# A change to a kernel

A Trainium2 kernel in Tile. Each change is traced through the code before it is run; then its result is given, and at the end why.

## The inputs

From the reference program:

~~~python
D_MODEL = 1024
BATCH = 1
SEQ = 256
DEPTH = 2
GRID_W = 64
CTX_LEN = 256
N_BRANCH = 3
BRANCH_WIDTH = D_MODEL // 2
RET_HEADS = 4
RET_HEAD_DIM = BRANCH_WIDTH // RET_HEADS
RET_WIDTH = RET_HEADS * RET_HEAD_DIM
RET_CHUNK = 128
LRU_WIDTH = BRANCH_WIDTH
LRU_BLOCKS = 8
LRU_BLOCK = LRU_WIDTH // LRU_BLOCKS
LRU_CONV = 4
LRU_CONV_PAD_LEFT = 1
LRU_C = 8.0
ATT_HEAD_DIM = 64
ATT_Q_HEADS = BRANCH_WIDTH // ATT_HEAD_DIM
ATT_KV_HEADS = 2
ATT_GROUP = ATT_Q_HEADS // ATT_KV_HEADS
ATT_WIDTH = ATT_Q_HEADS * ATT_HEAD_DIM
ATT_KV_WIDTH = ATT_KV_HEADS * ATT_HEAD_DIM
Q_BLOCK = 128
ROPE_THETA = 10000.0
D_FF = 256 * ((8 * D_MODEL // 3 + 255) // 256)
MACARON_WEIGHT = 0.5
N_SUB = 3
NORM_EPS = 1e-6
IN_SIZES = (RET_WIDTH, RET_WIDTH, RET_WIDTH, RET_WIDTH, LRU_WIDTH, LRU_WIDTH,
            ATT_WIDTH, ATT_KV_WIDTH, ATT_KV_WIDTH, N_BRANCH * D_MODEL)
D_IN = sum(IN_SIZES)
kernel_name = 'hybrid_retention_rglru_gqa_prefix_dit'
~~~

The reference program's inputs, by name, type and shape:

~~~text
x: float32 [1, 256, 1024]
c: float32 [1, 1024]
ctx: float32 [1, 256, 1024]
c_ctx: float32 [1024]
w_mod: float32 [2, 1024, 9216]
b_mod: float32 [2, 9216]
norm_g: float32 [2, 3, 1024]
ffn_w_in: float32 [2, 2, 1024, 5632]
ffn_w_out: float32 [2, 2, 2816, 1024]
w_in: float32 [2, 1024, 6912]
ret_decay_logit: float32 [2, 2, 4]
ret_norm_g: float32 [2, 512]
lru_conv_w: float32 [2, 4, 512]
lru_conv_b: float32 [2, 512]
lru_w_a: float32 [2, 2, 8, 64, 64]
lru_b_a: float32 [2, 2, 512]
lru_w_x: float32 [2, 2, 8, 64, 64]
lru_b_x: float32 [2, 2, 512]
lru_lambda: float32 [2, 2, 512]
attn_q_norm_g: float32 [2, 64]
attn_k_norm_g: float32 [2, 64]
w_branch: float32 [2, 3, 512, 1024]
w_out: float32 [2, 1024, 1024]
final_norm_g: float32 [1024]
~~~

## The kernel

This version passes the check below. Parts that the changes do not touch are left out, as marked.

~~~python
import math
from contextlib import ExitStack
import concourse.bass as bass
import concourse.tile as tile
from concourse import mybir
from concourse._compat import with_exitstack
F32 = mybir.dt.float32
F32R = mybir.dt.float32r
I32 = mybir.dt.int32
AF = mybir.ActivationFunctionType
ALU = mybir.AluOpType
AX = mybir.AxisListType
PSUM = bass.MemoryType.PSUM
P = 128
D = 1024
KD = D // P
SEQ = 256
CTX = 256
TOK = SEQ + CTX
DEPTH = 2
D_FF = 2816
KF = D_FF // P
RW = 512
EPS = 1e-6
C_RQ, C_RK, C_RV, C_RG = 0, 512, 1024, 1536
C_LX, C_LZ, C_AQ, C_AK, C_GT = 2048, 2560, 3072, 3584, 3840
K_SCALE = float(128 ** -0.5)
A_SCALE = 0.125
GELU_C = 0.044715
GELU_K = math.sqrt(2.0 / math.pi)
DW = 384
SW = 224
MA, MB = 4, 13
NA, NB = 2, 4
LAG = 3
TH = 72
JS, NF = 10, 2
RL, RM, RA = (0.8, 0.8), (0.8, 0.8), (1.33, 2.4)
_PLAIN = ["ret_decay_logit", "ret_norm_g", "attn_q_norm_g", "attn_k_norm_g", "final_norm_g"]
class Cols:
    def __init__(self, t, lo):
        self.t, self.lo = t, lo
    def __getitem__(self, key):
        c = key[-1]
        return self.t[(*key[:-1], slice(c.start - self.lo, (TOK if c.stop is None else c.stop) - self.lo))]
class Net:
    def __init__(self, ctx, tc, a, out):
        self.tc, self.nc, self.a, self.out = tc, tc.nc, a, out
        self.hold = []
        pool = lambda name, **k: ctx.enter_context(tc.tile_pool(name=name, bufs=1, **k))
        self.cp = pool("const")
        self.xp = pool("resid")
        self.wp = pool("weights")
        self.bp = pool("big")
        self.tp = pool("temps")
        self.sp = pool("small")
        self.ps = pool("psum", space=PSUM)
    def big(self, name, dt=F32, shape=None):
        return self.bp.tile(shape or [P, 4, 512], dt, tag="b8", name=name, bufs=11)
    def pair(self, name, lo, dt=F32):
        if lo:
            t = self.big(name, dt, [P, 2, 4, TOK - lo])
            return [Cols(t[:, i], lo) for i in range(2)]
        return [self.big(f"{name}{i}", dt) for i in range(2)]
    def tmp(self, name, shape=None, dt=F32):
        return self.tp.tile(shape or [P, 512], dt, tag="t2", name=name, bufs=9)
    def tiny(self, name, shape, dt=F32):
        return self.sp.tile(shape, dt, tag="ti", name=name, bufs=18)
    def mm_ps(self, name, shape=None):
        return self.ps.tile(shape or [P, 512], F32, tag="mm", name=name, bufs=4)
    def mx_ps(self, name, shape=None):
        return self.ps.tile(shape or [P, 512], F32, tag="mx", name=name, bufs=3)
    def sm_ps(self, name, shape=None):
        return self.ps.tile(shape or [P, 512], F32, tag="sm", name=name, bufs=1)
    def after_hold(self):
        es = ExitStack()
        for ins in self.hold:
            es.enter_context(self.tc.issue_after(ins))
        return es
    def wload(self, src, k0, nk, early=False):
        nc = self.nc
        n = src.shape[2]
        raw = self.wp.tile([P, 1024], F32, tag="raw", name="raw", bufs=4)
        if early:
            whl = self.big("whl", F32R, [P, 2, 1024])
            wh, wl = whl[:, 0], whl[:, 1]
        else:
            wh = self.wp.tile([P, 1024], F32R, tag="wh", name="wh", bufs=3)
            wl = self.wp.tile([P, 1024], F32R, tag="wl", name="wl", bufs=3)
        nc.sync.dma_start(raw[:, :nk * n], src[:, k0:k0 + nk].rearrange("p k n -> p (k n)"))
        with self.after_hold():
            nc.scalar.copy(wh[:, :nk * n], raw[:, :nk * n])
            nc.vector.tensor_tensor(wl[:, :nk * n], raw[:, :nk * n],
                                    wh[:, :nk * n].bitcast(F32), op=ALU.subtract)
        v = lambda t: t[:, :nk * n].rearrange("p (k n) -> p k n", k=nk)
        return v(wh), v(wl)
    def ffn_in(self, l, f, c):
        return self.a["ffn_in"][l, f, c]
    def gate_w(self, l, n, d):
        return self.a["w_in128"][l, 8 + n * KD + d]
    def mm3(self, out, ah, al, bh, bl, first, last):
        mm = self.nc.tensor.matmul
        mm(out, lhsT=ah, rhs=bh, start=first, stop=False)
        mm(out, lhsT=ah, rhs=bl, start=False, stop=False)
        mm(out, lhsT=al, rhs=bh, start=False, stop=last)
    def split(self, hi, lo, src):
        self.nc.scalar.copy(hi, src)
        self.nc.vector.tensor_tensor(lo, src, hi.bitcast(F32), op=ALU.subtract)
# ... lines 109 to 124 left out
    def softplus(self, out, v, n):
        nc = self.nc
        ts, tt, stt = nc.vector.tensor_scalar, nc.vector.tensor_tensor, nc.vector.scalar_tensor_tensor
        mk = lambda nm, dt=F32: self.sp.tile([P, n], dt, tag="spt", name=nm, bufs=10)
# ... lines 129 to 156 left out
    def constants(self):
        nc, a, cp = self.nc, self.a, self.cp
        cst = cp.tile([P, P + SW + DW], F32, name="cst")
        nc.scalar.dma_start(cst[:, 0:P + SW], a["k_const"][:, 0:P + SW])
        self.ident, self.sel, self.dist = cst[:, 0:P], cst[:, P:P + SW], cst[:, P + SW:]
        self.ones = cp.tile([P, P], F32, name="ones")
        nc.vector.memset(self.ones, 1.0)
        self.tiny_b = cp.tile([P, 1], F32, name="tiny_b")
        nc.vector.memset(self.tiny_b, 2.0 ** -100)
    def cond(self):
        nc, a = self.nc, self.a
        c = self.cp.tile([P, 16], F32, name="cc")
        nc.sync.dma_start(c, a["cc"])
        th = self.tiny("cth", [P, 16])
        nc.scalar.activation(th, c, AF.Tanh, scale=0.5)
        nc.vector.scalar_tensor_tensor(th, th, 1.0, c, op0=ALU.add, op1=ALU.mult)
        self.s_col = self.cp.tile([P, 2, KD], F32, name="s_col")
        nc.vector.tensor_scalar(self.s_col, th.rearrange("p (v k) -> p v k", v=2), 0.5, None, op0=ALU.mult)
        self.s_mod = self.cp.tile([P, KD, 32], F32, name="s_mod")
        nc.vector.memset(self.s_mod, 0.0)
        nc.vector.tensor_copy(self.s_mod[:, :, 0:2], self.s_col.rearrange("p v k -> p k v"))
    def load_x(self):
        nc, a = self.nc, self.a
        self.x = [self.xp.tile([P, TOK], F32, tag=f"x{d}", name=f"x{d}") for d in range(KD)]
        st = {}
        def load(d):
            nc.sync.dma_start(self.x[d], a["xT"][d])
        return st, load, lambda d: self.sumsq(d, st, 0, TOK)
    def mod_params(self, l, dma):
        t = self.cp.tile([P, 96], F32, tag="modp", name="modp", bufs=2)
        dma(t, self.a["modp"][l])
        return t[:, 0:72], t[:, 72:96]
    def layer_params(self, l):
# ... lines 190 to 193 left out
        t2 = cp.tile([P, 44], F32, tag="lrup", name="lrup", bufs=2)
        dma(t2, a["lrup"][l])
        self.lru_p = t2
        hb = cp.tile([P, 16], F32, tag="lruh", name="lruh", bufs=2)
        nc.vector.tensor_scalar(hb, t2[:, 20:36], 0.5, None, op0=ALU.mult)
        self.lru_hb = hb
        v = cp.tile([P, 16], F32, tag="spv", name="spv", bufs=2)
        z = cp.tile([P, 8], F32, tag="spz", name="spz", bufs=2)
# ... lines 202 to 204 left out
        spo = cp.tile([P, 16], F32, tag="spo", name="spo", bufs=2)
        self.softplus(spo, v, 16)
        f = cp.tile([P, 36], F32, tag="spf", name="spf", bufs=2)
# ... lines 208 to 211 left out
        g = cp.tile([P, 128], F32, tag="qkg", name="qkg", bufs=1)
# ... lines 213 to 217 left out
        tb = cp.tile([P, 2, 2, 2, 64], F32, tag="attb", name="attb", bufs=1)
# ... lines 219 to 228 left out
    def mod_out(self, part, s, q, n, src, bmod, ng, coef):
        nc = self.nc
        c = s * 24 + part * 8 + q
        bias = bmod[:, c:c + n].unsqueeze(2).broadcast_to([P, n, 2])
        o = self.cp.tile([P, n, 2], F32, tag=f"mod{part}{n}", name="mod_o", bufs=4 if n == 2 else 3)
        nc.vector.tensor_tensor(o, src, bias, op=ALU.add)
        if part == 1:
            g = ng[:, s * 8 + q:s * 8 + q + n].unsqueeze(2).broadcast_to([P, n, 2])
            nc.vector.scalar_tensor_tensor(o, o, 1.0, g, op0=ALU.add, op1=ALU.mult)
        elif part == 2:
            nc.vector.tensor_scalar(o, o, coef, None, op0=ALU.mult)
        return o
    def mod_first(self, part, i):
        nc = self.nc
        pr = self.mx_ps("modrow", [P, 256])
        w = self.a["w_mod256"][part * 4 + i]
        step = 2 if part else (4 if i == 1 else 8)
        for q in range(4):
            if 2 * q % step == 0:
                raw = (self.big("mraw", F32, [P, 8, 256]) if step == 8 else
                       self.wp.tile([P, 4, 256], F32, tag="raw", name="mraw", bufs=4) if step == 4 else
                       self.xp.tile([P, 2, 256], F32, tag=f"h{'hl'[q % 2]}{2 * i + q // 2}", name="mraw"))
                nc.sync.dma_start(raw, w[:, 2 * q:2 * q + step])
            for k in range(2):
                g = 2 * (q % 2) + k
                nc.tensor.matmul(pr[32 * g:32 * g + 32, :], lhsT=self.s_mod[:, 2 * q + k, :], rhs=raw[:, 2 * q % step + k],
                                 start=q < 2, stop=q >= 2, tile_position=(0, 32 * g))
        return pr
    def mod_first_out(self, part, i, pr, bmod, ng, tab):
        nc = self.nc
        row = self.tmp("mrow", [P, 256])
        nc.scalar.copy(row, pr)
        pt = self.sm_ps("modt", [P, 2, 4, 32])
        for j in range(2):
            nc.tensor.transpose(pt[:, j].rearrange("p g c -> p (g c)"), row[:, j * P:(j + 1) * P], self.ident)
        m = self.tiny("modm", [P, 2, 2])
        nc.vector.tensor_reduce(m, pt[:, :, :, 0:2].rearrange("p j g v -> p j v g"), AX.X, ALU.add)
        o = self.mod_out(part, 0, 2 * i, 2, m, bmod, ng, 1.0)
        for j in range(2):
            tab["BA"[part]][2 * i + j] = o[:, j]
        return o
    def start(self, bm, ng, tab):
        nc = self.nc
        mm = nc.tensor.matmul
        with self.tc.manual_schedule(engines={e.engine for e in (nc.tensor, nc.sync)}):
            st, load, square = self.load_x()
            prs, xa, ws = {}, [], []
            bs = self.cp.tile([P, KD, 4], F32R, name="bs")
            hold = []
            def products(part, i):
                prs[part, i] = self.mod_first(part, i)
            def scale(i):
                self.mod_first_out(1, i, prs[1, i], bm, ng, tab)
                t = self.big("xa", F32R, [P, 2, 2, TOK])
                xa.extend([t[:, 0], t[:, 1]])
                for d in (2 * i, 2 * i + 1):
                    for c, v in self.halves(0):
                        A, x = tab["A"][d][:, v:v + 1], self.x[d][:, c:c + 256]
                        hi, lo = (xa[d][:, e, c:c + 256] for e in range(2))
                        nc.scalar.activation(hi, x, AF.Copy, scale=A)
                        nc.vector.scalar_tensor_tensor(lo, x, A, hi.bitcast(F32), op0=ALU.mult, op1=ALU.subtract)
            def shift(i):
                for c, v in self.halves(0):
                    for d in (2 * i, 2 * i + 1):
                        hold[:] = self.modulate(d, r[:, c:c + 256], tab, c, v)
            def weights(i):
                ws.append(self.wload(self.a["ffn_first"], 2 * i, 2, early=True))
            def blocks(i, js):
                for j in js:
                    for k in range(2):
                        w = [t[:, k, j * P:(j + 1) * P] for t in ws[i]]
                        x = xa[2 * i + k]
                        self.mm3(ps[j], w[0], w[1], x[:, 0], x[:, 1], i + k == 0, i + k == 4)
            def fifth(i):
                for k in (2 * i, 2 * i + 1):
                    self.mm3(pb, wb[0][:, k], wb[1][:, k], self.hh[k], self.hl[k], k == 0, k == KD - 1)
            def table(i):
                o = self.mod_first_out(0, i, prs[0, i], bm, ng, tab)
                k = slice(2 * i, 2 * i + 2)
                self.split(bs[:, k, 0:2], bs[:, k, 2:4], o)
            warm = self.tmp("warm")
            nc.vector.memset(warm, 0.0)
            def busy(n):
                pw = self.mx_ps("warm")
                for _ in range(n):
                    mm(pw, lhsT=warm[:, 0:P].bitcast(F32R), rhs=warm.bitcast(F32R), start=True, stop=True)
            busy(10)
            products(1, 0)
            load(0)
            load(1)
            weights(0)
            scale(0)
            busy(8)
            ps = [self.mm_ps("pa") for _ in range(4)]
            for i in range(1, 4):
                blocks(i - 1, (0,))
                products(1, i)
                load(2 * i)
                load(2 * i + 1)
                weights(i)
                blocks(i - 1, (1, 2))
                for d in (2 * i - 2, 2 * i - 1):
                    square(d)
                scale(i)
                if i == 3:
                    self.h_tiles()
                    products(0, 0)
                blocks(i - 1, (3,))
            for d in (6, 7):
                square(d)
            blocks(3, (0,))
            products(0, 1)
            ms = self.token_ms(st, 0, 4)
            blocks(3, (1,))
            products(0, 2)
            wb = self.wload(self.ffn_in(0, 0, KF), 0, KD)
            table(0)
            r = self.tmp("rs")
            nc.scalar.copy(r, self.rstd_bcast(ms))
            table(1)
            products(0, 3)
            blocks(3, (2,))
            shift(0)
            table(2)
            shift(1)
            blocks(3, (3,))
            table(3)
            pb = self.mx_ps("pb")
            shift(2)
            shift(3)
            fifth(0)
            fifth(1)
            fifth(2)
            pt = self.mx_ps("beta", [4, 512])
            for k in range(KD):
                for e in range(2):
                    mm(pt, lhsT=bs[:, k], rhs=ws[k // 2][e][:, k % 2], start=k + e == 0, stop=k + e == KD)
            row = self.tmp("brow", [4, 512])
            nc.scalar.copy(row, pt)
            fifth(3)
            pt = self.sm_ps("betat", [P, 4, 2, 2])
            for j in range(4):
                nc.tensor.transpose(pt[:, j].rearrange("p e v -> p (e v)"), row[:, j * P:(j + 1) * P],
                                    self.ident[0:4, 0:4])
        beta = self.tiny("beta", [P, 4, 2])
        nc.vector.tensor_reduce(beta, pt.rearrange("p j e v -> p j v e"), AX.X, ALU.add)
        ths = []
        for j in range(4):
            th = self.tmp("th")
            nc.vector.tensor_tensor(th, ps[j], r, op=ALU.mult)
            for c, v in self.halves(0):
                nc.scalar.activation(th[:, c:c + 256], th[:, c:c + 256], AF.Silu, bias=beta[:, j, v:v + 1])
            ths.append(th)
        self.hold = hold
        return ths, pb
    def mod(self, l, s, coef, bmod, ng, parts=(0, 1, 2), tab=None):
        tab = tab or {n: [None] * KD for n in "ABG"}
        b0, nb = 2 * parts[0], 2 * len(parts)
        box = {}
        def step(b, j):
            nc = self.nc
            if not box:
                box["S"] = self.cp.tile([P, 2, 96], F32, tag="modS", name="modS", bufs=1)
            if j == 0:
                box["acc"] = [self.tmp(f"macc{v}") for v in range(2)]
            raw = self.wp.tile([P, 2, 512], F32, tag="raw", name="mraw", bufs=4)
            nc.sync.dma_start(raw, self.a["w_mod512"][l, s * 6 + b, :, 2 * j:2 * j + 2])
            for k in range(2):
                for v in range(2):
                    sc, acc = self.s_col[:, v, 2 * j + k:2 * j + k + 1], box["acc"][v]
                    if j + k == 0:
                        nc.vector.tensor_scalar(acc, raw[:, k], sc, None, op0=ALU.mult)
                    else:
                        nc.vector.scalar_tensor_tensor(acc, raw[:, k], sc, acc, op0=ALU.mult, op1=ALU.add)
            if j < 3:
                return
            for v in range(2):
                t = self.tmp("mtr")
                nc.vector.transpose(t, box["acc"][v])
                nc.vector.tensor_reduce(box["S"][:, v, 16 * (b - b0):16 * (b - b0) + 16],
                                        t.rearrange("p (b i) -> p b i", i=32), AX.X, ALU.add)
            if b < b0 + nb - 1:
                return
            n = 4 * nb
            mp = self.sm_ps("modp", [P, 2, n])
            S = box["S"][:, :, 0:16 * nb].rearrange("p v (t m) -> p v t m", m=4)
            for m in range(4):
                nc.tensor.matmul(mp, lhsT=self.sel[:, 96 - 32 * m:224 - 32 * m], rhs=S[:, :, :, m],
                                 start=m == 0, stop=m == 3)
            for i, part in enumerate(parts):
                o = self.mod_out(part, s, 0, 8, mp[:, :, 8 * i:8 * i + 8].rearrange("p v t -> p t v"), bmod, ng, coef)
                for d in range(KD):
                    tab["BAG"[part]][d] = o[:, d]
                tab["BAG"[part] + "t"] = o
        return tab, [lambda b=b, j=j: step(b, j) for b in range(b0, b0 + nb) for j in range(4)]
    def pump(self, n=1):
        with self.after_hold():
            for _ in range(min(n, len(self.bg))):
                self.bg.pop(0)()
    def drain(self, tab):
        while self.bg and not all(all(t is not None for t in tab[n]) for n in "ABG"):
            self.pump()
    def halves(self, lo):
        return [(c, 1 - i) for i, c in enumerate((0, CTX)) if c >= lo]
    def sumsq(self, d, st, c0, c1):
        nc = self.nc
        sq = st["sq"][d] if d in st.setdefault("sq", {}) else self.tmp("sq")
        st["sq"][d] = sq
        if d == 0:
            st["acc"] = sq
        nc.scalar.activation(sq[:, c0:c1], self.x[d][:, c0:c1], AF.Square)
        if 0 < d < KD - 1:
            nc.vector.tensor_tensor(st["acc"][:, c0:c1], st["acc"][:, c0:c1], sq[:, c0:c1], op=ALU.add)
        if d == KD - 1:
            st["last"] = sq
    def update(self, d, ps, tab, c0, c1, st, nlo):
        G = tab["G"][d]
        for c, v in self.halves(0):
            if c0 <= c < c1:
                self.nc.vector.scalar_tensor_tensor(
                    self.x[d][:, c:c + 256], ps[:, c:c + 256], G[:, v:v + 1], self.x[d][:, c:c + 256],
                    op0=ALU.mult, op1=ALU.add)
        if st is not None:
            self.sumsq(d, st, max(c0, nlo), c1)
    def rstd_bcast(self, v):
        nc = self.nc
        n = v.shape[1]
        y = self.rsqrt(v, [P, n])
        dg = self.tmp("dg", [P, n, P])
        for t in range(n):
            nc.vector.tensor_scalar(dg[:, t], self.ident, y[:, t:t + 1], None, op0=ALU.mult)
        r = self.mx_ps("rb", [P, n * P])
        mm = nc.tensor.matmul(r, lhsT=self.ones, rhs=dg.rearrange("p t n -> p (t n)"), start=True, stop=True)
        self.last_pe = mm.ins
        return r
    def token_ms(self, st, c, nt=2):
        nc = self.nc
        sp = self.sm_ps("ssq", [P, nt])
        for t in range(nt):
            for n in ("acc", "last"):
                mm = nc.tensor.matmul(sp[:, t:t + 1], lhsT=st[n][:, c + t * P:c + (t + 1) * P],
                                      rhs=self.ones[:, 0:1], start=n == "acc", stop=n == "last")
        self.last_pe = mm.ins
        v = self.tiny("rv", [P, nt])
        nc.vector.tensor_scalar(v, sp, 1.0 / D, EPS, op0=ALU.mult, op1=ALU.add)
        return v
    def h_tiles(self):
        self.hh = [self.xp.tile([P, TOK], F32R, tag=f"hh{d}", name=f"hh{d}") for d in range(KD)]
        self.hl = [self.xp.tile([P, TOK], F32R, tag=f"hl{d}", name=f"hl{d}") for d in range(KD)]
    def modulate(self, d, r, tab, c, v):
        nc = self.nc
        sl = slice(c, c + 256)
        A, B = (tab[n][d][:, v:v + 1] for n in "AB")
        h1, h2 = self.hh[d][:, sl], self.hl[d][:, sl]
        if d % 2 == 0:
            self.hn = self.tmp("hn", [P, 2, 256])
        t = self.hn[:, d % 2]
        nc.vector.scalar_tensor_tensor(t, self.x[d][:, sl], A, r, op0=ALU.mult, op1=ALU.mult)
        i1 = nc.scalar.activation(h1, t, AF.Identity, bias=B)
        i2 = nc.vector.scalar_tensor_tensor(h2, t, B, h1.bitcast(F32), op0=ALU.add, op1=ALU.subtract)
        return [i1.ins, i2.ins]
    def finish(self, tiles, tab, lo, st, nxt):
        nlo = nxt["lo"] if nxt else CTX
        if nxt:
            self.drain(nxt["tab"])
            self.h_tiles()
        ps = {d: self.mm_ps("pl") for d, _ in tiles}
        marks = []
        for c, v in self.halves(lo):
            n = 0
            for d, mms in tiles:
                for mm in mms(ps[d], c, c + 256):
                    with ExitStack() as es:
                        for at, ins in marks:
                            if n >= at:
                                es.enter_context(self.tc.issue_after(ins))
                        mm()
                    n += 1
                self.update(d, ps[d], tab, c, c + 256, st, nlo)
# ... lines 508 to 513 left out
    def ahead_tiles(self, nxt):
        self.drain(nxt["tab"])
        self.xs = []
        for i in range(0, 2 * KD, 6):
            n = min(6, 2 * KD - i)
            t = self.big("xs", F32R, [P, n, TOK - CTX + 2])
            self.xs += [t[:, k] for k in range(n)]
            self.split(t[:, 0::2, 0:2], t[:, 1::2, 0:2], nxt["tab"]["Bt"][:, i // 2:(i + n) // 2])
    def scale_ahead(self, d, nxt):
        A = nxt["tab"]["A"][d][:, 0:1]
        hi, lo = (self.xs[2 * d + i][:, 2:] for i in range(2))
        x = self.x[d][:, CTX:]
        self.nc.scalar.activation(hi, x, AF.Copy, scale=A)
        self.nc.vector.scalar_tensor_tensor(lo, x, A, hi.bitcast(F32), op0=ALU.mult, op1=ALU.subtract)
    def finish_ahead(self, tiles, tab, lo, st, nxt):
        nc = self.nc
        self.h_tiles()
        with self.tc.manual_schedule(engines={nc.tensor.engine}):
# ... lines 532 to 537 left out
            pss = [self.mm_ps(name) for _, name in self.pre]
            def blocks(ks):
                for k in ks:
                    for ((wh, wl), _), ps in zip(self.pre, pss):
                        self.mm3(ps[:, CTX - 2:], wh[:, k], wl[:, k], self.xs[2 * k], self.xs[2 * k + 1],
                                 k == 0, k == KD - 1)
# ... lines 544 to 554 left out
    def preload(self, items):
        self.pre = [(self.wload(src, 0, KD, early=True), name) for src, name in items]
    def proj_first(self, lo):
        pss = [self.mm_ps(name) for _, name in self.pre]
        mm = self.nc.tensor.matmul
        for sl in [slice(c, c + 256) for c, _ in self.halves(lo)]:
            for i in range(2):
                for ((wh, wl), _), ps in zip(self.pre, pss):
                    for k in range(KD):
                        if i:
                            mm(ps[:, sl], lhsT=wh[:, k], rhs=self.hl[k][:, sl], start=False, stop=k == KD - 1)
                            continue
                        for w in (wh, wl):
                            mm(ps[:, sl], lhsT=w[:, k], rhs=self.hh[k][:, sl], start=k == 0 and w is wh, stop=False)
        return pss
    def proj(self, src, lo, name, bank=None):
        wh, wl = self.wload(src, 0, KD)
        ps = (bank or self.mm_ps)(name)
        for k in range(KD):
            self.mm3(ps[:, lo:], wh[:, k], wl[:, k], self.hh[k][:, lo:], self.hl[k][:, lo:], k == 0, k == KD - 1)
        return ps
    def proj_tok(self, src, ts, name):
        n = src.shape[2]
        nk = 1024 // n
        ps = {t: self.mm_ps(name, [P, n]) for t in ts}
        mm = self.nc.tensor.matmul
        for k0 in range(0, KD, nk):
            wh, wl = self.wload(src, k0, nk)
            for k in range(nk):
                kk = k0 + k
                for t in ts:
                    sl = slice(t * P, (t + 1) * P)
                    mm(ps[t], lhsT=self.hh[kk][:, sl], rhs=wh[:, k], start=kk == 0, stop=False)
                    mm(ps[t], lhsT=self.hh[kk][:, sl], rhs=wl[:, k], start=False, stop=False)
                    mm(ps[t], lhsT=self.hl[kk][:, sl], rhs=wh[:, k], start=False, stop=kk == KD - 1)
        return ps
    def ffn_items(self, l, f):
        return [(self.ffn_in(l, f, o + j), "p" + "ab"[o > 0]) for j in range(2) for o in (0, KF)]
    def hidden(self, l, f, j, lo, first, out):
        nc = self.nc
        pa, pb, th = first.get(j, (None, None, None))
        bank = self.mx_ps if j == 2 and not first else None
        if th is None:
            if pa is None:
                pa = self.proj(self.ffn_in(l, f, j), lo, "pa", bank)
            th = self.tmp("th")
            nc.scalar.activation(th[:, lo:], pa[:, lo:], AF.Silu)
        if pb is None:
            pb = self.proj(self.ffn_in(l, f, KF + j), lo, "pb", bank)
        nc.vector.tensor_tensor(th[:, lo:], th[:, lo:], pb[:, lo:], op=ALU.mult)
        self.split(out[:, 0], out[:, 1], th[:, lo:])
        if j >= 2:
            self.pump(2 if len(self.bg) > TH or j % 8 == 5 else 1)
    def ffn(self, l, f, tab, lo, st, nxt, first=None):
        wout = self.a["ffn_out"][2 * l + f]
        for j0, j1 in ((0, JS), (JS, KF)):
            gs = {}
            if first is None:
                pss = self.proj_first(lo)
                first = {j: (pss[2 * j], pss[2 * j + 1], None) for j in range(2)}
            for j in range(j0, j1):
                if j % 2 == 0:
                    gt = self.big("g", F32R, [P, 2, 2, 512])
                gs[j] = gt[:, j % 2]
                self.hidden(l, f, j, lo, first, gs[j][:, :, lo:])
            self.drain(tab)
            nk = (j1 - j0) // 2
            ends = []
            for d in range(KD):
                ws = [(k0, self.wload(wout[d], k0, nk, j0 > 0 and d == KD - 1 and k0 > j0))
                      for k0 in (j0, j0 + nk)]
                def mms(ps, c0, c1, ws=ws):
                    for k0, (wh, wl) in ws:
                        for k in range(nk):
                            g = gs[k0 + k]
                            yield lambda: self.mm3(ps[:, c0:c1], wh[:, k], wl[:, k], g[:, 0, c0:c1], g[:, 1, c0:c1],
                                                   k0 + k == j0, k0 + k == j1 - 1)
                if j0 and d >= KD - NF:
                    ends.append((d, mms))
                    continue
                ps = self.mm_ps("po")
                for mm in mms(ps, lo, TOK):
                    mm()
                self.update(d, ps, tab, lo, TOK, st if j0 else None, nxt["lo"])
                self.pump()
                if d == 4 and j0:
                    self.preload(nxt["items"])
        self.finish(ends, tab, lo, st, nxt)
    def ffn_last(self, l, f, tab):
# ... lines 644 to 646 left out
        gs = []
        for j in range(KF):
            if j % 4 == 0:
                gt = self.big("g", F32R, [P, 4, 2, 256])
            gs.append(gt[:, j % 4])
            if j >= 2:
                self.hidden(l, f, j, CTX, {}, gs[j])
                continue
            ab = self.tmp("ab", [P, 2, 256])
            th = self.tmp("th", [P, 256])
            beta = self.tiny("beta", [P, 2])
            for i in range(2):
# ... lines 659 to 683 left out
        def mms(t, h, k0, w):
            for k in range(k0, k0 + 2):
                g = gs[k][:, :, t * P:t * P + P]
                self.mm3(po[t, h], g[:, 0], g[:, 1], w[0][:, k - k0], w[1][:, k - k0], k == 0, k == KF - 1)
        def rows(k0, h, early=False):
            return self.wload(self.a["ffn_out_last"][h], k0, 2, early)
        for k0 in range(0, KF - 4, 2):
# ... lines 691 to 718 left out
    def lru_gates_w(self, l, d):
        nc, a = self.nc, self.a
        raw = self.wp.tile([P, 2, 4, P], F32, tag="raw", name="bdr", bufs=4)
        nc.gpsimd.dma_start(raw, a["lru_w"][l, d])
        return raw
    def lru_gates_split(self, raw):
        bd = self.big("bd", F32R, [P, 2, 2, 4, P])
        with self.after_hold():
            self.split(bd[:, 0], bd[:, 1], raw)
        return bd[:, 0], bd[:, 1]
# ... lines 729 to 731 left out
        raws = [self.lru_gates_w(l, d) for d in range(2)]
# ... lines 733 to 803 left out
    def att_prep(self, l, lo, out):
# ... lines 805 to 823 left out
        pt = self.mx_ps("ktp", [P, 4, P])
# ... lines 825 to 827 left out
        pt = pt.rearrange("p t d -> p (t d)")
        kk = self.big("kk", F32R)
        KH, KL = [kk[:, 0], kk[:, 1]], [kk[:, 2], kk[:, 3]]
# ... lines 831 to 837 left out
        QS = self.pair("QS", lo, F32R)
# ... lines 839 to 873 left out
        rq8 = self.sp.tile([P, 32], F32, tag="rq8", name="rq8", bufs=1)
# ... lines 875 to 881 left out
        prs, PT = {}, {}
# ... lines 883 to 897 left out
        def turn(t, m, g):
            nk = 2 if t < 2 else 4
            pr = prs.pop((t, m, g))
            if m == 0:
                PT[t, g] = self.big(f"PT{g}", F32, [P, 4, 4, P])
            pt = self.mx_ps("ptp", [P, 4, P])
            for k in range(nk):
                nc.tensor.transpose(pt[:, k], pr[:, k * P:(k + 1) * P], self.ident)
            nc.scalar.copy(PT[t, g][:, :nk, m], pt[:, :nk])
        def values(t, m, g):
            if m < 3 or g == 0:
                return
            nk = 2 if t < 2 else 4
            po = self.mx_ps("apv", [P, 4, P])
            pts = [PT.pop((t, i)) for i in range(2)]
            for k in range(nk):
                for i in range(2):
                    nc.tensor.matmul(po[64 * i:64 * i + 64], lhsT=v[:, k, 64 * i:64 * i + 64], rhs=pts[i][:, k],
                                     start=k == 0, stop=k == nk - 1, tile_position=(0, 64 * i))
            sl = slice(t * P, (t + 1) * P)
            self.split(QS[0][:, :, sl], QS[1][:, :, sl], po)
# ... lines 919 to 929 left out
        for dst, w, t0, scale in ((kT, 1, 0, K_SCALE), (qT, 0, lo // P, 1.0), (v, 2, 0, None)):
# ... lines 931 to 1009 left out
    def gates(self, l, n, lo, out, every=KD):
        out[:] = self.pair("gth", lo)
        for d in range(KD):
            wh, wl = self.wload(self.gate_w(l, n, d), 0, KD)
            pg = self.mm_ps("gt")
            for k in range(KD):
                self.mm3(pg[:, lo:], wh[:, k], wl[:, k], self.hh[k][:, lo:], self.hl[k][:, lo:], k == 0, k == KD - 1)
                if (k + 1) % every == 0 and k < KD - 1:
                    yield
            self.nc.scalar.activation(out[d // 4][:, d % 4, lo:], pg[:, lo:], AF.Tanh, scale=0.5)
            yield
    def merge(self, l, n, y, lo, m32, mo=None, ths=None, every=4):
        nc, a = self.nc, self.a
        stt, tt = nc.vector.scalar_tensor_tensor, nc.vector.tensor_tensor
        yh, yl = y
        first = not m32
# ... lines 1026 to 1049 left out
    def weave(self, main, side, ratio):
        due = 0.0
        for _ in main:
            due += ratio
            while due >= 1:
                due -= 1
                next(side, None)
        for _ in side:
            pass
    def mixer(self, l, tab, lo, st, nxt):
        nc, a = self.nc, self.a
        y_lru, y_ret, qkv, att, m32 = [], [], [], [], []
        def lead(*gens):
            for g in gens:
                yield from g()
        lru = self.lru(l, lo, y_lru)
        for _ in range(4):
            next(lru)
        ths = [[] for _ in range(3)]
        gates = lambda n, every=KD: lambda: self.gates(l, n, lo, ths[n], every)
        self.weave(lru, lead(lambda: self.ret_proj(l, lo, qkv), gates(1)), RL[l])
        self.weave(lead(lambda: self.merge(l, 1, y_lru, lo, m32, ths=ths[1]), gates(0)),
                   lead(lambda: self.retention(l, lo, qkv, y_ret), lambda: self.att_prep(l, lo, att)), RM[l])
        with self.tc.manual_schedule(engines={nc.tensor.engine}):
            self.weave(self.attention(att, lo),
                       lead(lambda: self.merge(l, 0, y_ret, lo, m32, ths=ths[0], every=2), gates(2, 2)),
                       RA[l])
        if lo:
            self.preload(nxt["items"])
        mo = [self.pair(f"m{p}", lo, F32R) for p in "hl"]
        for _ in self.merge(l, 2, att[0], lo, m32, mo, ths[2]):
            pass
        ws = []
        if lo:
            self.ahead_tiles(nxt)
        for d in range(KD):
            w = self.wload(a["w_out"][l, d], 0, KD)
            def mms(ps, c0, c1, w=w):
                for k in range(KD):
                    yield lambda: self.mm3(ps[:, c0:c1], w[0][:, k], w[1][:, k], mo[0][k // 4][:, k % 4, c0:c1],
                                           mo[1][k // 4][:, k % 4, c0:c1], k == 0, k == KD - 1)
            if d >= KD - 2:
                ws.append((d, mms))
                continue
            ps = self.mm_ps("wo")
            for mm in mms(ps, lo, TOK):
                mm()
            self.update(d, ps, tab, lo, TOK, st, nxt["lo"])
            if lo:
                self.scale_ahead(d, nxt)
            if d == 3 and not lo:
                self.preload(nxt["items"])
        (self.finish_ahead if lo else self.finish)(ws, tab, lo, st, nxt)
    def run(self):
        nc = self.nc
        self.constants()
        self.cond()
        bm, ng = self.mod_params(0, nc.scalar.dma_start)
        tab = {n: [None] * KD for n in "ABG"}
        ths, pb = self.start(bm, ng, tab)
        first = {j: (None, None if j else pb, th) for j, th in enumerate(ths)}
        self.bg = self.mod(0, 0, 0.5, bm, ng, (2,), tab)[1]
        tabs = [[tab, None, None], [None] * 3]
        for l in range(DEPTH):
            for s in range(3):
                if l + s == 0:
                    continue
                if s == 0:
                    bm, ng = self.mod_params(l, nc.gpsimd.dma_start)
                tabs[l][s], steps = self.mod(l, s, 0.5, bm, ng)
                self.bg += steps
        for l in range(DEPTH):
# ... lines 1122 to 1125 left out
            lx = [(self.a["w_in128"][l, ct], "lx") for ct in range(4)]
            self.ffn(l, 0, tabs[l][0], 0, {}, dict(tab=tabs[l][1], lo=0, items=lx), None if l else first)
            self.mixer(l, tabs[l][1], lo, {}, dict(tab=tabs[l][2], lo=lo, items=self.ffn_items(l, 1)))
            if last:
# ... lines 1130 to 1133 left out
def tile_backbone(ctx: ExitStack, tc: tile.TileContext, a: dict, out: bass.AP):
    Net(ctx, tc, a, out).run()
# ... lines 1136 to 1140 left out
    def rope(hd):
        half = hd // 2
        freqs = (10000.0 ** (-np.arange(0, half, 2, dtype=np.float64) / half)).astype(f32)
        ang = [rows[:, None] * freqs[None], cols[:, None] * freqs[None]]
        c = np.concatenate([np.concatenate([np.cos(g), np.cos(g)], 1) for g in ang], 1)
        s = np.concatenate([np.concatenate([-np.sin(g), np.sin(g)], 1) for g in ang], 1)
        return np.stack([np.stack([t[:128], t[128:]], 1) for t in (c, s)], 1).astype(f32)
# ... lines 1148 to 1151 left out
def _packed(inputs):
    import numpy as np
    a = {n: np.asarray(v) for n, v in inputs.items()}
    def tiles(w, n):
        k, m = w.shape[-2:]
        w = w.reshape(*w.shape[:-2], k // P, P, m // n, n)
        i = w.ndim - 4
        return w.transpose(*range(i), i + 2, i + 1, i, i + 3)
    def cols(v):
        return np.swapaxes(v.reshape(*v.shape[:-1], -1, P), -1, -2)
    o = {}
    o["xT"] = np.concatenate([a["ctx"][0], a["x"][0]]).T.reshape(KD, P, TOK)
    o["cc"] = np.concatenate([cols(a["c"][0]), cols(a["c_ctx"])], 1)
    o["modp"] = np.concatenate([cols(a["b_mod"])] + [cols(a["norm_g"][:, s]) for s in range(3)], 2)
    o["lrup"] = np.concatenate([cols(a["lru_conv_w"][:, j]) for j in range(4)] + [cols(a["lru_conv_b"])]
                               + [cols(a[n][:, d]) for n in ("lru_b_a", "lru_b_x", "lru_lambda") for d in range(2)], 2)
    g = np.zeros((DEPTH, 2, P, 2, 4, P), np.float32)
    for i, n in enumerate(("lru_w_a", "lru_w_x")):
        for e in range(2):
            s = slice(64 * e, 64 * e + 64)
            g[:, :, s, i, :, s] = a[n][:, :, e::2].transpose(0, 1, 3, 2, 4)
    o["lru_w"] = g
    o["w_mod256"] = tiles(a["w_mod"][0, :, 0:2 * D], 256)
    o["w_mod512"] = tiles(a["w_mod"], 512)
    o["ffn_first"] = tiles(a["ffn_w_in"][0, 0, :, 0:512], 512)[0]
    o["ffn_in"] = tiles(a["ffn_w_in"], P)
    w = a["ffn_w_out"].reshape(2 * DEPTH, D_FF, D)
    o["ffn_out"] = tiles(w[:-1], P)
    o["ffn_out_last"] = tiles(w[-1], 512)
    w = a["w_in"]
    o["w_in512"] = tiles(np.concatenate([w[:, :, C_RQ:C_LX], w[:, :, C_AQ:C_AK]], 2), 512)
    o["w_in256"] = tiles(w[:, :, C_AK:C_GT], 256)[:, 0]
    o["w_in128"] = tiles(np.concatenate([w[:, :, C_LX:C_AQ], w[:, :, C_GT:]], 2), P)
    b = a["w_branch"]
    att = b[:, 2].reshape(DEPTH, 2, 4, 64, KD, P).transpose(0, 4, 1, 3, 2, 5).reshape(DEPTH, 1, KD, P, 4, P)
    o["w_branch"] = np.concatenate([tiles(b[:, :2], P), att], 1)
    o["w_out"] = tiles(a["w_out"], P)
    return o
def kernel(**inputs):
# ... lines 1191 to 1199 left out
    for name, v in data.items():
        v = _np.ascontiguousarray(v)
        arrays[f"in_{name}_dram"] = v
        aps[name] = nc.dram_tensor(f"in_{name}_dram", v.shape, mybir.dt.from_np(v.dtype), kind="ExternalInput").ap()
    out = nc.dram_tensor("out_0_dram", (1, SEQ, D), F32, kind="ExternalOutput").ap()
    with _tile.TileContext(nc, schedule_with_timeline_sim=True) as tc:
        tile_backbone(tc, aps, out)
    res = _run(nc, [arrays], core_ids=[0])
    return _np.asarray(res.results[0]["out_0_dram"])
~~~

## The check

Each version is built for the chip and then run in the instruction-level simulator with its race detector on. The run must end, and the outputs must be finite and agree with the reference within bounds. A version can fail by a data race, a semaphore race, a deadlock, NaN or inf, wrong values, a read of memory that it has not written, or a refusal by the build. The simulator fills memory that was never written with NaN and refuses most reads of bytes that still belong to an earlier tile. Tile gives a tile its slot at its first write; tiles of one tag take their slots in the order in which the code first writes them, while other ready work may be reordered; a deadlock over slots is found when the kernel is built. The race detector takes semaphore waits and drains, with what follows from them, as order. Queue order serves between TensorE's matmuls and transposes, except in the row-tile case below; on another engine it does not order a compute instruction's write after an earlier compute instruction's read, whatever the distance. It also counts as data races, when nothing orders them, two engines on one PSUM bank and 32-partition quadrant, reads included; two matmuls from different row tiles of one tiling mode into one bank and quadrant; and two Pool instructions in which different Q7 cores both read or both write the same 16 partitions, the cores being counted from each operand's start partition. A wait on an engine's compute instruction covers its earlier compute instructions. Most reads of SBUF or PSUM bytes last written under another tensor's name are refused, padding included.

## Change 1, to the kernel above

~~~diff
--- before.py
+++ after.py
@@ -242,16 +242,18 @@
         nc = self.nc
         pr = self.mx_ps("modrow", [P, 256])
         w = self.a["w_mod256"][part * 4 + i]
-        step = 2 if part else (4 if i == 1 else 8)
+        if part:
+            t = self.xp.tile([P, 8, 256], F32, tag=f"h{'hl'[i // 2]}{i % 2}", name="mraw")
+            raws = [t[:, 0:4], t[:, 4:8]]
+        else:
+            raws = [self.wp.tile([P, 4, 256], F32, tag="raw", name="mraw", bufs=4) for _ in range(2)]
+        for h, raw in enumerate(raws):
+            nc.sync.dma_start(raw, w[:, 4 * h:4 * h + 4])
         for q in range(4):
-            if 2 * q % step == 0:
-                raw = (self.big("mraw", F32, [P, 8, 256]) if step == 8 else
-                       self.wp.tile([P, 4, 256], F32, tag="raw", name="mraw", bufs=4) if step == 4 else
-                       self.xp.tile([P, 2, 256], F32, tag=f"h{'hl'[q % 2]}{2 * i + q // 2}", name="mraw"))
-                nc.sync.dma_start(raw, w[:, 2 * q:2 * q + step])
             for k in range(2):
                 g = 2 * (q % 2) + k
-                nc.tensor.matmul(pr[32 * g:32 * g + 32, :], lhsT=self.s_mod[:, 2 * q + k, :], rhs=raw[:, 2 * q % step + k],
+                nc.tensor.matmul(pr[32 * g:32 * g + 32, :], lhsT=self.s_mod[:, 2 * q + k, :],
+                                 rhs=raws[q // 2][:, 2 * (q % 2) + k],
                                  start=q < 2, stop=q >= 2, tile_position=(0, 32 * g))
         return pr
     def mod_first_out(self, part, i, pr, bmod, ng, tab):
@@ -272,7 +274,7 @@
         mm = nc.tensor.matmul
         with self.tc.manual_schedule(engines={e.engine for e in (nc.tensor, nc.sync)}):
             st, load, square = self.load_x()
-            prs, xa, ws = {}, [], []
+            prs, xa, wa, wb = {}, [], [], []
             bs = self.cp.tile([P, KD, 4], F32R, name="bs")
             hold = []
             def products(part, i):
@@ -287,100 +289,141 @@
                         hi, lo = (xa[d][:, e, c:c + 256] for e in range(2))
                         nc.scalar.activation(hi, x, AF.Copy, scale=A)
                         nc.vector.scalar_tensor_tensor(lo, x, A, hi.bitcast(F32), op0=ALU.mult, op1=ALU.subtract)
+            def fetch(i):
+                load(2 * i)
+                load(2 * i + 1)
+                wa.append(self.wload(self.a["ffn_first"], 2 * i, 2, early=True))
+            def fetch_b(h):
+                wb.append(self.wload(self.a["ffn_firstb"], 4 * h, 4, early=True))
+            def blocks(i, js):
+                for j in js:
+                    for k in range(2):
+                        if j < 4:
+                            w = [t[:, k, j * P:(j + 1) * P] for t in wa[i]]
+                        else:
+                            w = [t[:, 2 * (i % 2) + k, (j - 4) * P:(j - 3) * P] for t in wb[i // 2]]
+                        x = xa[2 * i + k]
+                        self.mm3(ps[j], w[0], w[1], x[:, 0], x[:, 1], i + k == 0, i + k == 4)
+            def table(i):
+                o = self.mod_first_out(0, i, prs[0, i], bm, ng, tab)
+                k = slice(2 * i, 2 * i + 2)
+                self.split(bs[:, k, 0:2], bs[:, k, 2:4], o)
             def shift(i):
                 for c, v in self.halves(0):
                     for d in (2 * i, 2 * i + 1):
                         hold[:] = self.modulate(d, r[:, c:c + 256], tab, c, v)
-            def weights(i):
-                ws.append(self.wload(self.a["ffn_first"], 2 * i, 2, early=True))
-            def blocks(i, js):
-                for j in js:
-                    for k in range(2):
-                        w = [t[:, k, j * P:(j + 1) * P] for t in ws[i]]
-                        x = xa[2 * i + k]
-                        self.mm3(ps[j], w[0], w[1], x[:, 0], x[:, 1], i + k == 0, i + k == 4)
+            def normed(j):
+                th = self.tmp("th")
+                nc.vector.tensor_tensor(th, ps[j], r, op=ALU.mult)
+                ths.append(th)
             def fifth(i):
                 for k in (2 * i, 2 * i + 1):
-                    self.mm3(pb, wb[0][:, k], wb[1][:, k], self.hh[k], self.hl[k], k == 0, k == KD - 1)
-            def table(i):
-                o = self.mod_first_out(0, i, prs[0, i], bm, ng, tab)
-                k = slice(2 * i, 2 * i + 2)
-                self.split(bs[:, k, 0:2], bs[:, k, 2:4], o)
+                    self.mm3(pb, wc[0][:, k], wc[1][:, k], self.hh[k], self.hl[k], k == 0, k == KD - 1)
+            def betas(w, n):
+                pt = self.sm_ps("beta", [4, n])
+                kk = 1024 // n
+                for k in range(KD):
+                    for e in range(2):
+                        mm(pt, lhsT=bs[:, k], rhs=w[k // kk][e][:, k % kk], start=k + e == 0, stop=k + e == KD)
+                row = self.tmp("brow", [4, n])
+                nc.scalar.copy(row, pt)
+                return row
+            def beta_out(row, n):
+                t = n // P
+                pt = self.sm_ps("betat", [P, t, 2, 2])
+                for j in range(t):
+                    nc.tensor.transpose(pt[:, j].rearrange("p e v -> p (e v)"), row[:, j * P:(j + 1) * P],
+                                        self.ident[0:4, 0:4])
+                beta = self.tiny("beta", [P, t, 2])
+                nc.vector.tensor_reduce(beta, pt.rearrange("p j e v -> p j v e"), AX.X, ALU.add)
+                return beta
             warm = self.tmp("warm")
             nc.vector.memset(warm, 0.0)
             def busy(n):
-                pw = self.mx_ps("warm")
+                pw = self.mm_ps("warm")
                 for _ in range(n):
                     mm(pw, lhsT=warm[:, 0:P].bitcast(F32R), rhs=warm.bitcast(F32R), start=True, stop=True)
             busy(10)
             products(1, 0)
-            load(0)
-            load(1)
-            weights(0)
+            fetch(0)
             scale(0)
-            busy(8)
-            ps = [self.mm_ps("pa") for _ in range(4)]
-            for i in range(1, 4):
-                blocks(i - 1, (0,))
-                products(1, i)
-                load(2 * i)
-                load(2 * i + 1)
-                weights(i)
-                blocks(i - 1, (1, 2))
-                for d in (2 * i - 2, 2 * i - 1):
-                    square(d)
-                scale(i)
-                if i == 3:
-                    self.h_tiles()
-                    products(0, 0)
-                blocks(i - 1, (3,))
-            for d in (6, 7):
+            products(1, 1)
+            fetch(1)
+            fetch_b(0)
+            busy(4)
+            ps = [self.mm_ps("pa") for _ in range(4)] + [self.mx_ps("pb") for _ in range(2)]
+            ths = []
+            blocks(0, (0, 1))
+            scale(1)
+            products(1, 2)
+            fetch(2)
+            blocks(0, (2, 3))
+            for d in range(4):
                 square(d)
-            blocks(3, (0,))
+            blocks(1, (0, 1))
+            scale(2)
+            products(1, 3)
+            fetch(3)
+            fetch_b(1)
+            blocks(1, (2, 3))
+            blocks(0, (4,))
+            for d in range(4, 6):
+                square(d)
+            scale(3)
+            products(0, 0)
+            self.h_tiles()
+            blocks(0, (5,))
+            blocks(1, (4,))
+            for d in range(6, 8):
+                square(d)
+            blocks(1, (5,))
             products(0, 1)
+            blocks(2, (0, 1))
             ms = self.token_ms(st, 0, 4)
-            blocks(3, (1,))
+            blocks(2, (2,))
+            table(0)
             products(0, 2)
-            wb = self.wload(self.ffn_in(0, 0, KF), 0, KD)
-            table(0)
+            blocks(2, (3, 4))
             r = self.tmp("rs")
             nc.scalar.copy(r, self.rstd_bcast(ms))
             table(1)
             products(0, 3)
-            blocks(3, (2,))
+            wc = self.wload(self.ffn_in(0, 0, KF + 2), 0, KD)
+            blocks(2, (5,))
             shift(0)
+            blocks(3, (0,))
+            normed(0)
             table(2)
             shift(1)
+            blocks(3, (1,))
+            normed(1)
+            table(3)
+            blocks(3, (2,))
+            normed(2)
+            shift(2)
             blocks(3, (3,))
-            table(3)
-            pb = self.mx_ps("pb")
-            shift(2)
+            normed(3)
             shift(3)
-            fifth(0)
-            fifth(1)
-            fifth(2)
-            pt = self.mx_ps("beta", [4, 512])
-            for k in range(KD):
-                for e in range(2):
-                    mm(pt, lhsT=bs[:, k], rhs=ws[k // 2][e][:, k % 2], start=k + e == 0, stop=k + e == KD)
-            row = self.tmp("brow", [4, 512])
-            nc.scalar.copy(row, pt)
-            fifth(3)
-            pt = self.sm_ps("betat", [P, 4, 2, 2])
-            for j in range(4):
-                nc.tensor.transpose(pt[:, j].rearrange("p e v -> p (e v)"), row[:, j * P:(j + 1) * P],
-                                    self.ident[0:4, 0:4])
-        beta = self.tiny("beta", [P, 4, 2])
-        nc.vector.tensor_reduce(beta, pt.rearrange("p j e v -> p j v e"), AX.X, ALU.add)
-        ths = []
+            ra = betas(wa, 512)
+            blocks(3, (4,))
+            pb = self.mm_ps("pb")
+            ba = beta_out(ra, 512)
+            rb = betas(wb, 256)
+            blocks(3, (5,))
+            bb = beta_out(rb, 256)
+            for i in range(4):
+                fifth(i)
         for j in range(4):
-            th = self.tmp("th")
-            nc.vector.tensor_tensor(th, ps[j], r, op=ALU.mult)
             for c, v in self.halves(0):
-                nc.scalar.activation(th[:, c:c + 256], th[:, c:c + 256], AF.Silu, bias=beta[:, j, v:v + 1])
-            ths.append(th)
+                nc.scalar.activation(ths[j][:, c:c + 256], ths[j][:, c:c + 256], AF.Silu, bias=ba[:, j, v:v + 1])
+        for j in range(2):
+            u = self.tmp("u")
+            nc.vector.tensor_tensor(u, ps[4 + j], r, op=ALU.mult)
+            for c, v in self.halves(0):
+                nc.vector.scalar_tensor_tensor(ths[j][:, c:c + 256], u[:, c:c + 256], bb[:, j, v:v + 1],
+                                               ths[j][:, c:c + 256], op0=ALU.add, op1=ALU.mult)
         self.hold = hold
-        return ths, pb
+        return {0: (None, 1, ths[0]), 1: (None, 1, ths[1]), 2: (None, pb, ths[2]), 3: (None, None, ths[3])}
     def mod(self, l, s, coef, bmod, ng, parts=(0, 1, 2), tab=None):
         tab = tab or {n: [None] * KD for n in "ABG"}
         b0, nb = 2 * parts[0], 2 * len(parts)
@@ -473,8 +516,11 @@
         nc.vector.tensor_scalar(v, sp, 1.0 / D, EPS, op0=ALU.mult, op1=ALU.add)
         return v
     def h_tiles(self):
-        self.hh = [self.xp.tile([P, TOK], F32R, tag=f"hh{d}", name=f"hh{d}") for d in range(KD)]
-        self.hl = [self.xp.tile([P, TOK], F32R, tag=f"hl{d}", name=f"hl{d}") for d in range(KD)]
+        self.hh, self.hl = [], []
+        for p, h in (("h", self.hh), ("l", self.hl)):
+            for i in range(2):
+                t = self.xp.tile([P, 4, TOK], F32R, tag=f"h{p}{i}", name=f"h{p}{i}")
+                h += [t[:, k] for k in range(4)]
     def modulate(self, d, r, tab, c, v):
         nc = self.nc
         sl = slice(c, c + 256)
@@ -601,7 +647,8 @@
             nc.scalar.activation(th[:, lo:], pa[:, lo:], AF.Silu)
         if pb is None:
             pb = self.proj(self.ffn_in(l, f, KF + j), lo, "pb", bank)
-        nc.vector.tensor_tensor(th[:, lo:], th[:, lo:], pb[:, lo:], op=ALU.mult)
+        if pb != 1:
+            nc.vector.tensor_tensor(th[:, lo:], th[:, lo:], pb[:, lo:], op=ALU.mult)
         self.split(out[:, 0], out[:, 1], th[:, lo:])
         if j >= 2:
             self.pump(2 if len(self.bg) > TH or j % 8 == 5 else 1)
@@ -1106,8 +1153,7 @@
         self.cond()
         bm, ng = self.mod_params(0, nc.scalar.dma_start)
         tab = {n: [None] * KD for n in "ABG"}
-        ths, pb = self.start(bm, ng, tab)
-        first = {j: (None, None if j else pb, th) for j, th in enumerate(ths)}
+        first = self.start(bm, ng, tab)
         self.bg = self.mod(0, 0, 0.5, bm, ng, (2,), tab)[1]
         tabs = [[tab, None, None], [None] * 3]
         for l in range(DEPTH):
@@ -1174,6 +1220,7 @@
     o["w_mod256"] = tiles(a["w_mod"][0, :, 0:2 * D], 256)
     o["w_mod512"] = tiles(a["w_mod"], 512)
     o["ffn_first"] = tiles(a["ffn_w_in"][0, 0, :, 0:512], 512)[0]
+    o["ffn_firstb"] = tiles(a["ffn_w_in"][0, 0, :, D_FF:D_FF + 256], 256)[0]
     o["ffn_in"] = tiles(a["ffn_w_in"], P)
     w = a["ffn_w_out"].reshape(2 * DEPTH, D_FF, D)
     o["ffn_out"] = tiles(w[:-1], P)
~~~

### Trace

1. The hunks, in order.
- `mod_first`: part 1 now loads one `[P, 8, 256]` F32 tile under `xp` tags hh0, hh1, hl0, hl1; part 0 uses two "raw" tiles; the `rhs` index changes.
- `start`: lists `wa`, `wb`; helpers `fetch`, `fetch_b`, `normed`, `betas`, `beta_out`; `blocks` gains j = 4, 5.
- `busy` moves from tag "mx" to "mm". `ps` gains two "mx" tiles, `pb` moves to "mm", "beta" moves to "sm". The order of calls is rewritten.
- Tail of `start`: Silu in place, new "u" tiles, a dict is returned.
- `h_tiles`: four `[P, 4, TOK]` tiles replace sixteen `[P, TOK]` tiles.
- `hidden`: `if pb != 1`. `run`: takes the dict. `_packed`: new `ffn_firstb`.

2. `mod_first` indices. The old operand was row `2q + k` of `w`. The new one is `raws[q // 2][:, 2 * (q % 2) + k]`. For q=0,k=0 it is row 0; for q=2,k=1 it is raws[1][1], row 5; for q=3,k=1 it is raws[1][3], row 7. All equal `2q + k`. The tags for i = 0..3 are hh0, hh1, hl0, hl1, the same four that `h_tiles` now names, each 8 KiB per partition. The old total was 16 × 2 KiB, the new one 4 × 8 KiB, so SBUF use is unchanged. `modulate` writes the h tiles in `shift(0)`, after `products(1, 3)` has read the last "mraw", so each single slot can be released.

3. Tag "b8", `bufs=11`. In write order: wa0, xa0, wa1, wb0, xa1, wa2, xa2, wa3, wb1, xa3. That is ten tiles; part 0 no longer uses `big`. Ten fit in eleven slots even if none is released. `fetch_b` has n=256, nk=4, filling 1024 columns, and `t[:, 2 * (i % 2) + k, ...]` of `wb[i // 2]` is contraction tile `2i + k`, matching `xa[2 * i + k]`.

4. Tag "mm", `bufs=4`. Both "warm" tiles are written before `ps[0..3]` and have no later reader. `pb` is first written in `fifth(0)`, after `normed(0..3)` has read all four `ps` tiles. A slot is free by then.

5. Tag "mx", `bufs=3`. Who holds the slots? The tiles in first-write order, with the last reader of each:
- pr(1,0), read by `nc.scalar.copy(row, pr)` in `scale(0)`; pr(1,1), pr(1,2), pr(1,3) likewise in `scale(1..3)`.
- `ps[4]`, first written in `blocks(0, (4,))`, last read by `tensor_tensor(u, ps[4 + j], r, ...)` after the manual block.
- pr(0,0) from `products(0, 0)`, read only in `table(0)`.
- `ps[5]`, first written in `blocks(0, (5,))`, held as long as `ps[4]`.
- pr(0,1) from `products(0, 1)`, read in `table(1)`.
- pr(0,2) from `products(0, 2)`, read in `table(2)`.
- "rb" from `rstd_bcast`, read by `nc.scalar.copy(r, ...)`.
- pr(0,3), read in `table(3)`.

6. Running the count. At `blocks(0, (4,))` the live tiles are pr(1,3) and `ps[4]`. `scale(3)` frees pr(1,3). After `products(0, 0)` and `blocks(0, (5,))` the three slots hold `ps[4]`, pr(0,0), `ps[5]`. From here only one slot rotates, because `ps[4]` and `ps[5]` still take matmuls in `blocks(2, ...)` and `blocks(3, (4,))`, `blocks(3, (5,))`, later in the TensorE order that `manual_schedule` fixes.

7. Can pr(0,1) get the slot of pr(0,0)? The release needs only `nc.scalar.copy(row, pr)` of `table(0)`. ScalarE is not among the manually scheduled engines, so that copy may run early although written later. It needs a "t2" slot, and "t2" tiles are first written in code order. Ahead of this "mrow" come warm, four mrows, and eight "sq" tiles. All eight squares depend only on loads of x. Live at that point: sq0 (acc) and sq7 (last), both read in `token_ms`; the others are released after their adds. `bufs=9` leaves room, so the copy can be hoisted. The earlier kernel also had room without hoisting, so this is new, but it resolves: `products(0, 1)` proceeds once the copy is done. Its "raw" tiles follow those of `products(0, 0)`, already consumed.

8. pr(0,2) needs the slot of pr(0,1). The release is the copy in `table(1)`, into `row = self.tmp("mrow", ...)`. In code order the "t2" tiles around it are: mrow of `table(0)`, then `r = self.tmp("rs")` and `dg = self.tmp("dg")` inside `rstd_bcast`, then mrow of `table(1)`. First writes go dg, then `r`, then mrow(1). `dg` depends on `ms`, from `token_ms`, which is ahead of `products(0, 2)` on TensorE, so it can be written. `r` is first written by `nc.scalar.copy(r, self.rstd_bcast(ms))`, which reads "rb".

9. "rb" is written by the matmul `matmul(r, lhsT=self.ones, rhs=dg...)`. In the manual TensorE order it stands after `products(0, 2)` and `blocks(2, (3, 4))`, and in tag "mx" it is first written after pr(0,2). The chain closes:
- the first matmul of `products(0, 2)` waits for an "mx" slot;
- `ps[4]` and `ps[5]` cannot release before later TensorE work;
- pr(0,1) releases only after the mrow(1) copy;
- mrow(1) is first written after `r` in tag "t2";
- `r` waits for "rb";
- "rb" comes after pr(0,2).
Even with the tag order of "t2" set aside, a second knot follows. With pr(0,2) in the rotating slot, "rb" needs the copy in `table(2)`, whose mrow comes after `r` and after the "hn" tiles of `shift(0)` and the "th" of `normed(0)`. Hoisting it would again break the first-write order. No assignment of three slots satisfies these orders.

10. Comparison with the earlier code. There `ps` used only "mm", so all three "mx" slots rotated: at "rb" the live tiles were pr(0,1) and pr(0,2) after `table(0)` freed pr(0,0), three in all with "rb". The two long-lived "pb" tiles are what remove that room.

11. Remaining places, briefly. In `betas`, `stop=k + e == KD` holds at k=7, e=1, and `w[k // kk][e][:, k % kk]` gives kk=2 for 512 and kk=4 for 256. The "sm" tiles beta, betat, beta, betat are each read before the next is written. `wc` is `ffn_in(0, 0, KF + 2)`, paired with key 2 of the dict. `ffn_firstb` covers columns D_FF to D_FF+256, the b-halves of j = 0, 1, with `(u + bb) * silu` matching the old product. How `pb != 1` evaluates on a tile object is not settled by the printed lines. `rsqrt`, `finish` and `finish_ahead` are partly left out.

12. Weighing. The slot cycle in tag "mx", steps 8 and 9, rests on printed lines and on the first-write order of tags, so it holds on every schedule and would be found when the kernel is built. The tag order alone (pr(0,2) before "rb", `r` before mrow(1)) is enough, without the manual TensorE order. The comparison `pb != 1` is met during tracing but shows no fault on the printed lines. The forecast is a deadlock over PSUM slots at `products(0, 2)`.

Verdict before the run: it deadlocks (chance of passing: 6 in 100).

### Result

The version deadlocked.

~~~text
DeadlockException: Deadlock detected!
Tile raw_525 (needed by I-528, InstDMACopy from kernel.py::90) is waiting for a slot of tag 'raw' (without tag= or offset=, a tile's tag is its name) of pool 'weights' (bufs=4); all of that tag's slots are held by mraw_456, mraw_457, mraw_513, mraw_514.
Tile modrow_455 (needed by I-460, InstMatmult from kernel.py::255) is waiting for a slot of tag 'mx' of pool 'psum' (bufs=3); all of that tag's slots are held by modrow_402, pb_189, pb_190.
If the tiles on a line above must be live at the same time, raise bufs= for their tag or give some of them another tag.
  line 1252, in kernel: with _tile.TileContext(nc, schedule_with_timeline_sim=True) as tc:
~~~

## Trying a fix

Steps 8 and 9 found it. modrow_455 (I-460) is `products(0, 2)`'s tile; modrow_402 is `products(0, 1)`'s, pb_189 and pb_190 are `ps[4]` and `ps[5]`. raw_525, `wc`'s, waits behind mraw_456, mraw_457, mraw_513, mraw_514. Each table must precede the rotating slot's next claimant.

~~~diff
--- before.py
+++ after.py
@@ -383,10 +383,9 @@
             blocks(2, (2,))
             table(0)
-            products(0, 2)
+            table(1)
             blocks(2, (3, 4))
             r = self.tmp("rs")
             nc.scalar.copy(r, self.rstd_bcast(ms))
-            table(1)
-            products(0, 3)
+            products(0, 2)
             wc = self.wload(self.ffn_in(0, 0, KF + 2), 0, KD)
             blocks(2, (5,))
@@ -395,4 +394,5 @@
             normed(0)
             table(2)
+            products(0, 3)
             shift(1)
             blocks(3, (1,))
~~~

The one rotating "mx" slot now passes from pr(0,1) to "rb", pr(0,2) and pr(0,3), and each release has its "t2" tile ahead of the next claimant. The four "raw" slots drain in the same order. Both tag counts stay within `bufs`. A fault hidden behind the deadlock remains possible: the coarser h tiles, the in-place products or `pb != 1`, though the code was traced to its end before the scheduler refused it. Chance of passing: 85 in 100.

The patched version passed the check.

The run confirms that the edits clear the deadlock in the build and the simulator; the patched version was not run on a chip. The patch cures the fault by reordering and gives up the earlier places of `products(0, 2)` and `products(0, 3)` in the TensorE order. "Each table must precede" is too strong: `table(0)` still follows `products(0, 1)`, its copy being free to run early. No hunk was tested alone.

## Why change 1 failed

The deciding rule is Tile's, not a skill page's: tiles of one tag are first written in code order. A copy on ScalarE may run ahead of its place in the code, but not past a "t2" tile that waits for a later "mx" tile. The earlier kernel had the same late copy, but its `ps` tiles were all "mm", so two "modrow" tiles and "rb" fitted in the three "mx" slots.

On a chip. The build stops while the instructions are being ordered, so no program exists and nothing reaches a chip.

The trace in hindsight. Steps 8 and 9 decided it, and the holders in the message match: both "pb" tiles and one "modrow".

Step 9 is false in "Even with the tag order of "t2" set aside, a second knot follows". That knot, at `table(2)`, rests on the same order; without it the copy could run early. The patched version avoids it by placing `products(0, 2)` after "rb". It also places `products(0, 3)`, which now needs the slot of `products(0, 2)`, after `table(2)`, so that the copy may follow `r`, the "hn" tiles and the "th" of `normed(0)` without holding up earlier TensorE work.

The message supports step 7: the tile of `products(0, 1)` got its slot although `table(0)` is written later. The doubt over `pb != 1` in step 11 is settled, as the patched version keeps that line and passed. Step 8 passed through `rsqrt`, which is left out, without depending on its body.

To carry over. When a change parks long-lived tiles in a tag with few `bufs`, count the slots left to rotate and follow the last reader of each rotating tile. If that reader writes a tile of another tag, check that the earlier tiles of that tag do not wait on a later tile of the first.
